# A change to a kernel

A Trainium2 kernel in Tile. Each change is traced through the code before it is run; then its result is given, and at the end why.

## The inputs

From the reference program:

~~~python
D_MODEL = 1024
BATCH = 1
SEQ = 512
DEPTH = 1
N_META = 16
GRID_W = 64
NA_WIN_ROWS = 8
NA_WIN_COLS = 16
NA_HEADS = 8
NA_HEAD_DIM = 64
NA_WIDTH = NA_HEADS * NA_HEAD_DIM
GLA_HEADS = 4
GLA_DK = 64
GLA_DV = 128
GLA_KW = GLA_HEADS * GLA_DK
GLA_VW = GLA_HEADS * GLA_DV
GLA_GATE_RANK = 16
GLA_GATE_TAU = 16.0
GLA_CHUNK = 64
MIX_WIDTH = NA_WIDTH + GLA_VW
IN_COLS = 3 * NA_WIDTH + 2 * GLA_KW + 2 * GLA_VW + 2 * GLA_GATE_RANK
D_FF = 2816
CONV_W = 3
RMS_EPS = 1e-6
N_HEADS = 8
HEAD_DIM = 64
ATTN_WIDTH = N_HEADS * HEAD_DIM
IDX_HEADS = 8
IDX_DIM = 64
TOPK_MAX = 256
Q_BLOCK = 128
CONV_CH = 512
CONV_WIDTH = 31
D_FF_2 = -(-8 * D_MODEL // (3 * 256)) * 256
N_MOD = 6
EPS = 1e-6
_drawn_inputs = setup_inputs
def setup_inputs(seed=0):
    out = dict(first_inputs(seed))
    for name, value in second_inputs(seed + 1).items():
        if name != "x":
            out[name + "_2"] = value
    return out
def setup_inputs(seed=0):
    import zlib
    import numpy as np
    out = dict(_drawn_inputs(seed))
    spreads = {}
    factors = {'ffn_conv_b': 3.201,
     'norm_mix_g_2': 8.0,
     'b_dw_2': 23.913,
     'conv_ln_g_2': 37.753,
     'conv_ln_b_2': 39.032,
     'norm_ffn_g_2': 8.0,
     'b_ada_2': 4.335,
     'norm_final_g_2': 7.697}
    for name, (base, spread) in spreads.items():
        noise = np.random.default_rng([zlib.crc32(name.encode()), seed]).standard_normal(out[name].shape)
        drawn = base * np.exp(spread * noise) if base else spread * noise
        out[name] = __import__('jax').numpy.asarray(drawn.astype(out[name].dtype))
    for name, factor in factors.items():
        out[name] = (out[name] * factor).astype(out[name].dtype)
    return out
~~~

## The kernel

This version passes the check below. Parts that the changes do not touch are left out, as marked.

~~~python
import numpy as np
import concourse.bass as bass
import concourse.bacc as bacc
import concourse.tile as tile
from concourse import mybir
from concourse.bass_utils import run_bass_kernel_spmd
F32 = mybir.dt.float32
F32R = mybir.dt.float32r
I32 = mybir.dt.int32
AF = mybir.ActivationFunctionType
OP = mybir.AluOpType
PSUM = bass.MemoryType.PSUM
D = 1024
FF = 2816
NF = FF // 128
NT = 37
NQ = 6
TILES = (2, 3, 0, 1)
NFI = 2
XA = 2
XB = 2
NLA = 6
WFI = 2
WLA = 5
URGENT = 3
LAZY = 0.2
RES_LAG = 0.5
BIG = 1.0e30
SENT = -3.0e38
# ... lines 30 to 42 stand in the diff
        ("conv_ln_g", 4), ("conv_ln_b", 4), ("norm_ffn_g_2", 8), ("b_ada", 48), ("c_2", 8), ("meta15", 8)]
VOFF = {}
_n = 0
# ... lines 46 to 49 left out
def stream_plan():
    u = []
    def fm(w, c0, n=128):
        u.append((w, "fm", (c0, n), 8 * n))
# ... lines 54 to 67 left out
    for k in range(8):
        u.append(("w_o", "mv", (k, 1, 0, 1024), 1024))
# ... lines 70 to 72 left out
    for k in range(NF):
        u.append(("w_ffn_out", "mv", (k, 1, 0, 1024), 1024))
# ... lines 75 to 105 left out
    for _, _, _, n in units:
# ... lines 107 to 111 left out
def pack(ins):
# ... lines 113 to 118 left out
    for (name, kind, a, n), (ld, off) in zip(units, where):
# ... lines 120 to 122 left out
        elif kind == "mv":
            k0, nk, c0, m = a
# ... lines 125 to 140 left out
    meta = np.asarray(ins["meta_tokens"])
# ... lines 142 to 147 left out
    row = np.stack([np.asarray(ins["norm_mix_post"])[0], np.asarray(ins["norm_ffn_post"])[0],
                    np.asarray(ins["norm_final_g_2"]), np.asarray(ins["norm_mix_pre"])[0],
                    np.asarray(ins["norm_ffn_pre"])[0]])
# ... lines 151 to 158 left out
    ident = np.eye(128, dtype=f)
    nam = np.zeros((3, 16, 48), f)
# ... lines 161 to 165 left out
        nam[v] = np.where(ok, 0.0, BIG)
    nam = np.tile(nam.transpose(1, 0, 2).reshape(16, 144), (8, 1))
# ... lines 168 to 174 left out
    same = (p[:, None] // 64) == (p[None, :] // 64)
# ... lines 176 to 182 left out
class Order:
    def __init__(self):
        self.clk = {"PE": 0.0, "DVE": 0.0, "ACT": 0.0, "POOL": 0.0, "DMA": 0.0}
        self.chain = 0.0
        self.last = "PE"
        self.threads = []
# ... lines 189 to 193 left out
        self.chain = t + (0.0 if e == "PE" else 0.125)
        self.last = e
    def now(self):
        return self.clk["PE"]
    def dma(self, n):
        self.clk["DMA"] = max(self.clk["DMA"], self.now()) + 0.00036 * n
        return self.clk["DMA"] + 2.0
    def spawn(self, gen, prio=1, bg=None):
        self.nspawn += 1
        self.threads.append([prio, self.nspawn, gen, 0.0, None, bg])
        self.threads.sort(key=lambda t: (t[0], t[1]))
    def signal(self, name):
        self.ev[name] = self.chain
    def until(self, *names):
        yield lambda: all(n in self.ev for n in names)
        yield max(self.ev[n] for n in names)
    def run(self):
        while self.threads:
            pick = None
            for th in self.threads:
                if th[4] is not None:
                    if not th[4]():
                        continue
                    th[4] = None
                if th[3] > self.now() or (th[5] is not None and self.clk["DVE"] > self.now() + th[5]):
                    continue
                pick = th
                break
# ... lines 222 to 227 stand in the diff
            self.chain = self.now()
            self.last = "PE"
            try:
# ... lines 231 to 233 left out
                elif r is not None:
                    pick[3] = r
            except StopIteration:
                self.threads.remove(pick)
def _n(ap):
    n = 1
    for s in ap.shape[1:]:
        n *= s
    return n
class Eng:
    def __init__(self, eng, name, order, cost):
        self._e, self._name, self._o, self._c = eng, name, order, cost
    def __getattr__(self, k):
        f = getattr(self._e, k)
        def g(*a, **kw):
            aps = [x for x in list(a) + list(kw.values()) if hasattr(x, "shape")]
            ns = [_n(x) for x in aps]
            psum = any(x.space == PSUM for x in aps)
            self._o.op(self._name, self._c(k, max(ns or [0]), psum, sum(hasattr(x, "shape") for x in list(a[2:]) + [kw.get("bias"), kw.get("scale")])))
# ... lines 253 to 270 left out
        self.pool, self.o, self.name, self.shape, self.n = pool, order, name, shape, n
        self.free = [0.0] * n
    def need(self, k=1):
        while True:
            if len(self.free) < k:
                yield lambda: len(self.free) >= k
            elif sorted(self.free)[k - 1] > self.o.now():
                yield sorted(self.free)[k - 1]
            else:
                return
    def get(self):
        t = min(self.free)
        self.free.remove(t)
        self.o.chain = max(self.o.chain, t)
        return self.pool.tile(self.shape, F32, name=self.name, tag=self.name, bufs=self.n)
    def put(self):
        self.free.append(self.o.chain)
class Halves:
    def __init__(self, tiles):
        self.tiles = tiles
# ... lines 291 to 294 left out
class Weights:
    RAWS = 4
    def __init__(self, nc, sb, S, V, order, wpk, t2):
        self.nc, self.sb, self.S, self.V, self.o, self.wpk, self.t2 = nc, sb, S, V, order, wpk, t2
# ... lines 299 to 310 left out
    def splitter(self):
        for u in range(len(self.units)):
# ... lines 313 to 316 left out
            src, ready = self.raws.pop(u)
            src = src[:, :n]
# ... lines 319 to 347 left out
    def free(self, u):
        self.parts.pop(u)
        if self.small.pop(u):
# ... lines 351 to 353 left out
def body(tc, A, dbg=None):
    nc = tc.nc
    with tc.tile_pool(name="sb", bufs=1) as sb, tc.tile_pool(name="ps", bufs=1, space=PSUM) as ps, \
            tc.tile_pool(name="dr", bufs=1, space=bass.MemoryType.DRAM) as dr:
        with tc.manual_schedule():
            _body(tc, nc, sb, ps, dr, A, dbg or (lambda n, ap: None))
def _body(tc, nc, sb, psp, dr, A, dbg):
    O = Order()
    V, S, G = Eng(nc.vector, "DVE", O, _dve), Eng(nc.scalar, "ACT", O, _act), Eng(nc.gpsimd, "POOL", O, _pool)
    T, Y, Q = nc.tensor, nc.sync, nc.gpsimd
    P1 = Slots(psp, O, "p1", [128, 512], 4)
    P2 = Slots(psp, O, "p2", [128, 1024], 2)
    AX = mybir.AxisListType.X
    def t2(name, dt=F32):
        return sb.tile([128, 544], dt, name=name, tag="t2", bufs=NT)
    W = Weights(nc, sb, S, V, O, A["wpk"], t2)
    def w4(name):
        return sb.tile([128, 1024], F32, name=name, tag="w4", bufs=4)
    def q4(name, dt=F32):
        return sb.tile([128, 4, 512], dt, name=name, tag="q4", bufs=NQ)
# ... lines 374 to 380 stand in the diff
            O.op("PE", 0.055)
        elif lhsT.dtype == F32:
            O.op("PE", max(0.214, n / 600.0 + 0.006))
        else:
            O.op("PE", max(0.107, n / 2400.0 + 0.002))
        T.matmul(out, lhsT=lhsT, rhs=rhs, start=start, stop=stop, skip_group_check=True)
# ... lines 387 to 391 left out
    cst = sb.tile([128, 528], F32, name="cst")
    vec = sb.tile([128, NVEC], F32, name="vec")
    gmask = sb.tile([128, 256], I32, name="gmask")
    ones = sb.tile([128, 128], F32, name="ones")
    mhalf = sb.tile([128, 4], F32, name="mhalf")
    jk = sb.tile([128, 512], mybir.dt.bfloat16, name="jk")
# ... lines 398 to 400 left out
    ident = C("ident")
    def late_const(name):
        o, n = CST[name]
        t = t2(name)
        Q.dma_start(t[:, :n], A["cst"][:, o:o + n])
        return t[:, :n]
    def vc(name, i=0, n=1):
        return vec[:, VOFF[name] + i:VOFF[name] + i + n]
    def hv(i):
# ... lines 410 to 415 stand in the diff
    def store_x(dst, x):
        for i in range(2):
            Y.dma_start(dst[:, hv(i)], x[i])
# ... lines 419 to 428 left out
    def row_rstd(src, P=128, ready=()):
        ss = sm("ss")
        for i in range(2):
            if ready:
                yield ready[i]
            S.activation(jk[:P], src[i][:P], AF.Square, scale=1.0 / 32, accum_out=ss[:P, i:i + 1])
# ... lines 435 to 439 left out
    def new_u():
        u["h"] = sb.tile([128, 8, 528], F32R, name="uh", tag="uh", bufs=1)
        u["l"] = sb.tile([128, 8, 528], F32R, name="ul", tag="ul", bufs=1)
    def pre(xt, P, c0, gain, shift, name, slots, ready=()):
# ... lines 444 to 446 left out
        for i in range(2):
            if shift is None:
                V.scalar_tensor_tensor(xs[i][:P], xt[i][:P], r, gain[:P, hv(i)], OP.mult, OP.mult)
# ... lines 450 to 504 left out
    until = O.until
# ... lines 506 to 535 left out
    def rbi(ap, r=8):
        return ap.rearrange("p (r b i) -> p r b i", r=r, b=4)
    def blocked(ap):
        return ap.rearrange("p (b r i) -> p r b i", r=8, b=4)
    vP, kT, qP = {}, {}, {}
    vPm = smw("vPm")
    qPm = smw("qPm")
    L = {}
# ... lines 544 to 564 left out
    def na_bias(n):
        j, b = na_units[n]
        for h in (2 * j, 2 * j + 1):
            if b == 0:
                r = t2("rpb")
                Q.dma_start(r[:, :384], A["rpbx"][h])
# ... lines 571 to 578 left out
            m = C("nam").rearrange("p (v b j) -> p v b j", v=3, b=3)[:, var, b0:b0 + nb].unsqueeze(2).to_broadcast([128, nb, 8, 16])
            G.tensor_tensor(t[:, 16:16 + 128 * nb].rearrange("p (b r j) -> p b r j", b=nb, r=8), m,
                            r[:, 128 * b0:128 * (b0 + nb)].rearrange("p (b r j) -> p b r j", b=nb, r=8), OP.subtract)
# ... lines 582 to 586 left out
            if b == 1:
                bias.pop(("r", h))
# ... lines 589 to 596 left out
    def na_unit(n):
# ... lines 598 to 601 left out
        nb = hi - lo
        w = 128 * nb
        k0, loc, met = (0, 16, 0) if lo == 0 else (16 + 128 * lo, 0, w)
# ... lines 605 to 614 stand in the diff
        for hp in range(2):
            mn = sm("mn")
            t = t2("sc")
            V.tensor_tensor_reduce(t[:, :w + 16], pss[hp][:, :w + 16], bias.pop((n, 2 * j + hp))[:, 16 - loc:32 - loc + w], 1.0, 3.0e38, OP.add, OP.min, mn[:, :1])
            P1.put()
            S.activation(t[:, :w + 16], t[:, :w + 16], AF.Exp, bias=mn[:, :1], scale=-1.0, accum_out=su[:, hp:hp + 1])
            sc.append(t)
# ... lines 622 to 624 left out
        for hp in range(2):
            V.tensor_scalar(sc[hp][:, :w + 16], sc[hp][:, :w + 16], ri[:, hp:hp + 1], None, op0=OP.mult)
        yield O.chain
        pT = []
        for hp in range(2):
            yield from P1.need()
            ps = P1.get()
            for c in range(nb):
                tr(ps[:, 128 * c:128 * c + 128], sc[hp][:, loc + 128 * c:loc + 128 * c + 128], ident)
            tr(ps[:16, 384:512], sc[hp][:, met:met + 16], ident)
            yield O.chain
            t = t2("pT")
            S.copy(t[:, :w], ps[:, :w])
            V.tensor_copy(t[:16, 384:512], ps[:16, 384:512])
            P1.put()
            pT.append(t)
            if hp == 0:
# ... lines 642 to 650 left out
        for c in range(nb + 1):
            for hp in range(2):
                h = 2 * j + hp
                d = slice(64 * hp, 64 * hp + 64)
                if c < nb:
                    mm(o[d], vB[:, lo + c, 64 * h:64 * h + 64], pT[hp][:, 128 * c:128 * c + 128], c == 0, False, hp)
                else:
                    mm(o[d], vM[:16, 64 * h:64 * h + 64], pT[hp][:16, 384:512], False, True, hp)
        L["on", j] += 1
        if L["on", j] == 4:
            if j == 0:
                L["OT"] = q4("OT")
# ... lines 663 to 668 stand in the diff
            if n > 2:
                yield from until(("na", n - 3))
# ... lines 671 to 673 left out
    m15 = sb.tile([128, 8], F32, name="m15")
    def na_meta():
        yield from until("kq0", "kq1", "kq2", "kq3", "vB")
        sc = smw("msc")
        scv = sc[:16].rearrange("p (j a k) -> p j a k", j=4, a=2)
        for hp in range(2):
            yield from P1.need()
# ... lines 681 to 687 stand in the diff
            V.tensor_tensor(scv[:, :, hp], v, mn[:16, :4].unsqueeze(2).to_broadcast([16, 4, 16]), OP.subtract)
            P1.put()
            yield None
        p = smw("mp")
        S.activation(p[:16], sc[:16], AF.Exp, scale=-1.0)
# ... lines 693 to 699 left out
        for h in range(8):
            tr(pt[:16, 16 * h:16 * h + 16], p[:16, 16 * h:16 * h + 16], ident[:16, :16])
        pT = smw("mpT")
# ... lines 703 to 707 left out
        for h in range(8):
            mm(o[:16, 64 * h:64 * h + 64], pT[:16, 16 * h:16 * h + 16], L["vM"][:16, 64 * h:64 * h + 64], True, True)
        om = t2("Om")
        V.tensor_tensor(om[:16, :512].rearrange("p (h d) -> p h d", h=8), o[:16].rearrange("p (h d) -> p h d", h=8),
                        r[:16, :8].unsqueeze(2).to_broadcast([16, 8, 64]), OP.mult)
# ... lines 713 to 720 left out
        for j in range(4):
            tr(pt[:, 16 * j:16 * j + 16], om[:16, 128 * j:128 * j + 128], ident[:16, :16])
        V.tensor_tensor(m15[:, 0:4], pt[:, :64].rearrange("p (j c) -> p j c", j=4)[:, :, 15], vc("na_out_gain", 0, 4), OP.mult)
        P1.put()
# ... lines 725 to 731 stand in the diff
            yield from P1.need()
            ps = P1.get()
            for j in range(4):
                tr(ps[:, 128 * j:128 * j + 128], OTt[:, j, 128 * t:128 * t + 128], ident)
# ... lines 736 to 743 left out
        for t in range(4):
            tr(rb[:, 128 * t:128 * t + 128], r[:, t:t + 1].to_broadcast([128, 128]), ident)
        yield O.chain
        for j in range(4):
# ... lines 748 to 751 left out
            O.spawn(split_mix(j, m, O.chain), 1)
            yield None
        O.signal("nm")
    def split_mix(k, m, ready):
# ... lines 756 to 758 left out
        S.copy(mh[k][:, :512], m[:, :512])
        yield O.chain
        V.tensor_tensor(ml[k][:, :512], m[:, :512], mh[k][:, :512].bitcast(F32), OP.subtract)
# ... lines 762 to 804 left out
    def gla_dec(d, p, y, reset):
# ... lines 806 to 811 left out
        rest = t2("rest")[:, :528]
# ... lines 813 to 828 left out
        S.activation(e, b, AF.Exp, scale=-t)
        S.activation(b, b, AF.Exp, scale=t)
        S.activation(rest, rest, AF.Exp, scale=t)
# ... lines 832 to 843 left out
    vt, ke, at, og = {}, {}, {}, {}
# ... lines 845 to 872 left out
    def gla_at():
        yield from until("dk00", "dk01", "dk10", "dk11")
        for t in (4, 0, 1, 2, 3):
# ... lines 876 to 879 left out
            for hh in range(2):
                yield from P1.need()
                ps = P1.get()
                sl = slice(64 * hh, 64 * hh + 64)
# ... lines 884 to 898 left out
    def gla_state():
        yield from until("ke", "vt", "nm")
        for d in range(2):
            L["st", d] = sb.tile([128, 16, 128], F32, name="st", tag="q4", bufs=NQ)
# ... lines 903 to 928 left out
    def gla_out(t):
# ... lines 930 to 933 left out
        for h in range(4):
            p, hh = divmod(h, 2)
            sl = slice(64 * hh, 64 * hh + 64)
# ... lines 937 to 1020 left out
    def tok_major(seq, get, need, done, order=(0, 1, 2, 3), extra=(0, 0), room=None, freed=None):
# ... lines 1022 to 1029 left out
        for n, (k, i, hs) in enumerate(seq):
# ... lines 1031 to 1051 left out
            for hf in hs:
                left[i, hf] -= 1
                if not left[i, hf]:
                    O.chain = O.now()
                    O.signal(("acc", i, hf))
                    if hf == 0:
                        O.spawn(done(i, t, acc[i]), 0)
    def row_tile(src):
        t = w4("row")
        Q.dma_start(t, src.to_broadcast([128, 1024]))
        return t
    def residual(i, acc, g, x, norm):
# ... lines 1064 to 1066 left out
        for hf in range(2):
            yield O.clk["DVE"] - RES_LAG
            y = t2("y")[:, :512]
            if norm:
                V.scalar_tensor_tensor(y, acc[hf], r, g[:, hv(hf)], OP.mult, OP.mult)
            else:
                V.tensor_tensor(y, acc[hf], g[:, hv(hf)], OP.mult)
# ... lines 1074 to 1076 left out
            ready.append(O.chain)
        return ready
    def p2_banks():
        yield from P2.need(2)
        a, b = P2.get(), P2.get()
        L["banks"] = [a[:, :512], a[:, 512:], b[:, :512], b[:, 512:]]
    def mat15():
        w0 = next(i for i, x in enumerate(W.units) if x[0] == "w_o")
        acc = [t2("acc15")[:, :512] for _ in range(2)]
        raw = {}
        def load(k):
            if k < 8:
# ... lines 1089 to 1096 stand in the diff
            yield ready[k]
            w = raw.pop(k)
            for hf in range(2):
                if k == 0:
                    V.tensor_scalar(acc[hf], w[:, hv(hf)], m15[:, 0:1], None, op0=OP.mult)
                else:
                    V.scalar_tensor_tensor(acc[hf], w[:, hv(hf)], m15[:, k:k + 1], acc[hf], OP.mult, OP.add)
            yield O.chain
            ready.append(load(k + 2))
        O.spawn(col15(acc), 0)
    def col15(acc15):
        c15 = sm("c15")
        for hf in range(2):
            yield from P1.need()
            ps = P1.get()
            for c in range(4):
                tr(ps[:, 128 * c:128 * c + 128], acc15[hf][:, 128 * c:128 * c + 128], ident)
# ... lines 1114 to 1116 left out
        def col_rstd(c):
# ... lines 1118 to 1124 left out
            mm(ps[:, 0:1], ones, s1[:, :1], True, True)
# ... lines 1126 to 1130 left out
        V.tensor_tensor(h15[:, :8], h15[:, :8], vc("meta15", 0, 8), OP.add)
        yield from col_rstd(h15[:, :8])
# ... lines 1133 to 1138 stand in the diff
    mod = sb.tile([128, 48], F32, name="mod")
    cact = sb.tile([128, 8], F32, name="cact")
    s1 = sb.tile([128, 16], F32, name="s1")
    def ada():
        order = (0, 1, 2, 3, 6, 7, 8, 9, 4, 5, 10, 11)
        wts = {}
        def load(n):
            if n < 48:
                wts[n] = w4("wada")
                Q.dma_start(wts[n], A["wada"][4 * order[n // 4] + n % 4])
        load(0)
        load(1)
        yield O.now() + 6.0
        yield from until("rows", "c15")
        for m, i in enumerate(order):
# ... lines 1154 to 1156 left out
            for k in range(8):
                if k % 2 == 0:
                    load(4 * m + k // 2 + 2)
                    wt = wts.pop(4 * m + k // 2)
                w = wt[:, hv(k % 2)]
# ... lines 1162 to 1165 left out
                yield max(O.chain, O.now() + ADA_GAP)
            O.spawn(ada_sum(m, i, a, O.chain), 0)
# ... lines 1168 to 1174 left out
        ps = P1.get()
# ... lines 1176 to 1192 left out
        for ps, c, o, n, left, right in segs:
# ... lines 1194 to 1197 left out
        for tap, ps, c, o in seam:
# ... lines 1199 to 1203 left out
    def ffn1():
# ... lines 1205 to 1228 left out
        for f in range(2, NF):
            pair = []
            for part in range(2):
# ... lines 1232 to 1238 left out
                P2.put()
                pair.append(t)
# ... lines 1241 to 1244 left out
    def gsplit():
        parts = L["parts"] = {}
        L["ahead"] = 3
        def ahead():
            for i in range(NF):
                yield lambda: len(parts) < L["ahead"] and i in gt
                h, l = t2("gh", F32R), t2("gl", F32R)
                src = gt.pop(i)
                O.chain = 0.0
                S.copy(h[:, :512], src[:, :512])
                V.tensor_tensor(l[:, :512], src[:, :512], h[:, :512].bitcast(F32), OP.subtract)
# ... lines 1256 to 1258 left out
        O.spawn(ahead(), 0)
    def tile_of(parts, t):
        return tuple(x[:, 128 * t:128 * t + 128] for x in parts)
    def ffn_out(done, first, halves=False):
        parts = L.pop("parts")
        L["ahead"] = 6
        seq = by_tiles(NF, first, NFI, NLA, halves)
        yield from tok_major(seq, lambda k, t: tile_of(parts[k], t), lambda k, t: (("x", k),), done,
                             extra=(len(seq) - 4 * NLA - 8, XA if first else 0), freed=parts.pop)
        for k in range(NF):
            EV.pop(("x", k))
    gates = [dr.tile([128, 512], F32, name="gd%d" % i) for i in range(16)]
    kT2, qT2, vt2, zc, qi, sel = {}, {}, {}, {}, {}, {}
    def proj512(evac, M=128, slots=P1):
        us = yield from W.take()
        yield from slots.need()
# ... lines 1275 to 1283 stand in the diff
        B = L.pop("banks")
        B[1], B[2] = B[2], B[1]
        us = []
        for i in range(4):
            us.append((yield from W.take()))
            yield from fm(us[i], [(B[i][:Ms[i], :256], 0, 256)], Ms[i])
            yield None
        yield from until("u2", "u3")
        for i in range(4):
            yield from fm(us[i], [(B[i][:Ms[i], 256:], 256, 256)], Ms[i])
            W.free(us[i])
            evacs[i](B[i])
            if i > 1:
                P2.put()
            yield None
    def to(dic, key, name, scale=None, sig=None):
        def f(ps):
            t = t2(name)
            if scale is None:
                S.copy(t[:, :512], ps)
            else:
                S.activation(t[:, :512], ps, AF.Copy, scale=scale)
            dic[key] = t
            if sig:
# ... lines 1308 to 1324 stand in the diff
            tr(pw[:, 8 * t:8 * t + 8], L["kiw"][64:72, 128 * t:128 * t + 128], ident[64:72, 64:72])
        V.tensor_scalar(wi, pw[:, :32], 8.0 ** -0.5, None, op0=OP.mult)
        P1.put()
        yield from until("qi0", "qi1", "qi2", "qi3")
        for t in (1, 2, 3):
            w = 128 * (t + 1)
            sc = t2("isc")
# ... lines 1332 to 1339 stand in the diff
                if j == 0:
                    V.tensor_scalar(sc[:, :w], r[:, :w], wi[:, 8 * t:8 * t + 1], None, op0=OP.mult)
# ... lines 1342 to 1344 left out
            V.tensor_tensor(sc[:, w - 128:w], sc[:, w - 128:w], C("caus"), OP.add)
            sel[t] = sc
# ... lines 1347 to 1354 stand in the diff
        for t in (1, 2, 3):
            yield from until("isc%d" % t)
# ... lines 1357 to 1362 left out
                yield None
            V.tensor_scalar(sc[:, :w], sc[:, :w], -2.0e38, BIG, op0=OP.is_gt, op1=OP.mult)
# ... lines 1365 to 1373 stand in the diff
        w = 128 * (t + 1)
        yield from until("sel%d" % t, "k2%d" % j, "q2%d" % j)
# ... lines 1376 to 1384 stand in the diff
            mn = sm("mn")
            s = t2("sc2")
            V.tensor_tensor_reduce(s[:, :w], pss[hp][:, :w], sel[t][:, :w], slopes[2 * j + hp], 3.0e38, OP.add, OP.min, mn[:, :1])
            P1.put()
            S.activation(s[:, :w], s[:, :w], AF.Exp, bias=mn[:, :1], scale=-1.0, accum_out=su[:, hp:hp + 1])
            sc.append(s)
# ... lines 1391 to 1393 left out
        for hp in range(2):
            S.activation(sc[hp][:, :w], sc[hp][:, :w], AF.Copy, scale=ri[:, hp:hp + 1])
        yield O.chain
        pT = []
        for hp in range(2):
            yield from P1.need()
            ps = P1.get()
            for c in range(t + 1):
                tr(ps[:, 128 * c:128 * c + 128], sc[hp][:, 128 * c:128 * c + 128], ident)
            o = t2("pT")
            S.copy(o[:, :w], ps[:, :w])
            P1.put()
            pT.append(o)
            if hp == 0:
# ... lines 1408 to 1415 left out
        for c in range(t + 1):
            for hp in range(2):
                h = 2 * j + hp
                mm(o[64 * hp:64 * hp + 64], vt2[c][:, 64 * h:64 * h + 64], pT[hp][:, 128 * c:128 * c + 128], c == 0, c == t, hp)
# ... lines 1420 to 1453 left out
    def conv_norm(t):
# ... lines 1455 to 1457 left out
        for j in range(4):
            tr(pt[:, 128 * j:128 * j + 128], cv[j][:, 128 * t:128 * t + 128], ident)
# ... lines 1460 to 1467 left out
        V.tensor_scalar(cn[t][:, :512], pt, mv[:, 0:1], r, op0=OP.subtract, op1=OP.mult)
        P1.put()
        O.signal("cn%d" % t)
    def conv_act(j):
# ... lines 1472 to 1474 left out
        for t in range(4):
            tr(pt[:, 128 * t:128 * t + 128], cn[t][:, 128 * j:128 * j + 128], ident)
        yield O.chain
        o = t2("cs")
        S.activation(o[:, :512], pt, AF.Silu, bias=vc("conv_ln_b", j), scale=vc("conv_ln_g", j))
        P1.put()
        ch[j], cl[j] = t2("ch", F32R), t2("cl", F32R)
        S.copy(ch[j][:, :512], o[:, :512])
        yield O.chain
        V.tensor_tensor(cl[j][:, :512], o[:, :512], ch[j][:, :512].bitcast(F32), OP.subtract)
        O.signal("conv%d" % j)
    Mx = {}
    def gate_load(i):
        if i < 16:
# ... lines 1489 to 1496 stand in the diff
            if c % 2 == 0:
                us = yield from W.take()
            if c == 8:
# ... lines 1500 to 1502 left out
                for d in (kT2, qT2, vt2, sel):
                    d.clear()
                yield from until("conv0", "conv1", "conv2", "conv3")
                cv.clear()
                cn.clear()
            src = (lambda k: (ch[k], cl[k])) if conv_part else (lambda k: (L["yh"][:, k], L["yl"][:, k]))
            gate_load(c + 2)
            g = L["g", c]
            S.activation(g[:, :512], g[:, :512], AF.Sigmoid)
            yield from P1.need()
            ps = P1.get()
            yield from fm(us, [(ps, 0, 512)], kt=4, src=src, off=128 * (c % 2), mw=256)
            V.tensor_tensor(g[:, :512], ps, g[:, :512], OP.mult)
            P1.put()
            if c % 2:
                W.free(us)
            yield O.chain if conv_part else None
            if conv_part:
                a, g = L.pop(("g", i)), L.pop(("g", c))
                G.tensor_tensor(g[:, :512], a[:, :512], g[:, :512], OP.add)
                h, l = t2("Mh", F32R), t2("Ml", F32R)
                S.copy(h[:, :512], g[:, :512])
                O.spawn(merge_low(i, h, l, g, O.chain), 0)
    def merge_low(i, h, l, g, ready):
        yield ready
        V.tensor_tensor(l[:, :512], g[:, :512], h[:, :512].bitcast(F32), OP.subtract)
# ... lines 1529 to 1531 left out
    def load_X(src, q):
        for t in range(4):
            X[t] = new_x()
            load_x(X[t], src[128 * t:128 * t + 128], q=q)
    def proj528(evac, M=128):
        us = yield from W.take()
        yield from P2.need()
        ps = P2.get()
        yield from fm(us, [(ps[:M, 240:512], 0, 272), (ps[:M, 512:768], 272, 256)], M)
        W.free(us)
        evac(ps)
        P2.put()
# ... lines 1544 to 1558 stand in the diff
    def keep(dic, key, name, sig, scale=None, M=128):
        def f(ps):
            t = t2(name)[:, :528]
            if scale is None:
                S.copy(t[:M], ps[:M, 240:768])
            else:
                S.activation(t[:M], ps[:M, 240:768], AF.Copy, scale=scale)
            dic[key] = t
            O.signal(sig)
# ... lines 1568 to 1570 left out
        def f(ps):
            sgm[j] = t2("sgm")
            S.activation(sgm[j][:, :512], ps, AF.Sigmoid)
        return f
    def ev_a(j):
        def f(ps):
            z = t2("zp")
            V.memset(z[:, 0:30], 0.0)
            V.tensor_tensor(z[:, 30:542], ps, sgm.pop(j)[:, :512], OP.mult)
            zc[j] = z
            O.signal("z%d" % j)
        return f
    def main():
# ... lines 1584 to 1586 left out
        B = L.pop("banks")
        us = []
        for i in range(4):
            us.append((yield from W.take()))
# ... lines 1591 to 1593 left out
        rows.clear()
        for i in range(4):
# ... lines 1596 to 1600 left out
            bt = blocked(t[:, :512])
            S.copy(bt[:, 0:4], rbi(B[i][:, 16:272], 4))
            S.copy(bt[:, 4:8], rbi(b[:, :256], 4))
            V.tensor_copy(vPm[:, 16 * i:16 * i + 16], B[i][:, 0:16])
            P1.put()
            if i % 2:
                P2.put()
            O.signal("v%d" % i)
# ... lines 1609 to 1614 stand in the diff
        O.spawn(na_thread(1), 2)
        O.spawn(na_meta(), 3)
        O.spawn(na_mix(), 1)
        O.spawn(gla_decay(), 2)
        O.spawn(gla_v(), 3)
        O.spawn(gla_ke(), 3)
        O.spawn(gla_at(), 4)
        O.spawn(gla_state(), 2)
        for t in (4,) + TILES:
            O.spawn(gla_out(t), 1)
# ... lines 1625 to 1629 left out
        O.spawn(mat15(), 1, bg=BG15)
# ... lines 1631 to 1643 left out
        rows["pre"] = row_tile(A["row"][4:5])
        load_X(A["x"], Q)
# ... lines 1646 to 1651 stand in the diff
                rows.clear()
                O.signal("rows")
# ... lines 1654 to 1663 left out
        yield from tok_major(seq, mixed, mixed_at, res0, order=TILES,
                             room=[("mix0",), ("mix0",), ("st",), ("gp0", "gp1", "gp2", "gp3")])
        dbg("#ffn1", None)
        S.activation(cact, vc("c_2", 0, 8), AF.Silu)
        O.spawn(ada(), -1, bg=BGLAG)
        yield from ffn1()
        dbg("#ffn out 1", None)
        O.signal("ada more")
        for n in ("u0", "u1", "u2", "u3"):
            EV.pop(n)
        for k in range(8):
            mh[k] = ml[k] = None
        g1 = row_tile(A["row"][1:2])
        def res1(i, t, acc):
# ... lines 1678 to 1681 left out
            yield from pre(X[t], 128, 128 * t, s1[:, 0:8], mod[:, 0:8], "u%d" % t, P2 if t < 2 else P1, ready)
            store_x(xdr[128 * t:128 * t + 128], X[t])
# ... lines 1684 to 1689 stand in the diff
        O.spawn(conv(1), -1, bg=BGLAG)
# ... lines 1691 to 1710 stand in the diff
        for n in range(4):
            us = yield from W.take()
            yield W.ready[us]
            wh, wl = W.parts[us]
            for kk in range(2):
                k = 2 * n + kk
                for t in range(4):
                    for i, (a, w) in enumerate(((u["h"], wh), (u["l"], wh), (u["h"], wl))):
                        mm(acc[t], a[:, k, 128 * t:128 * t + 128], w[:, hv(kk)], k == 0 and i == 0, k == 7 and i == 2)
                yield None
            W.free(us)
        for t in range(4):
            vt2[t] = t2("v2")
            S.copy(vt2[t][:, :512], acc[t])
            if t % 2:
                P2.put()
        O.signal("v2")
        dbg("#conv proj", None)
        O.spawn(at_thread(0), 1)
        O.spawn(at_thread(1), 1)
        for j in range(NU, 4):
            yield from proj512(ev_a(j), slots=P2)
# ... lines 1733 to 1738 stand in the diff
        yield from until(("g", 0, 0), ("g", 0, 1))
        g2 = row_tile(gdr[0:1])
        yield from merge()
        dbg("#w_out", None)
        load_X(xdr, Q)
        def res2(i, t, acc):
# ... lines 1745 to 1747 left out
            yield from pre(X[t], 128, 128 * t, s1[:, 8:16], mod[:, 24:32], "u%d" % t, P2 if t < 2 else P1, ready)
        yield from tok_major(by_tiles(8, 0, WFI, WLA), lambda k, t: tile_of(Mx[k], t), lambda k, t: (("x", k),), res2, extra=(0, XB))
        for k in range(8):
            EV.pop(("x", k))
        dbg("#ffn2", None)
        Mx.clear()
# ... lines 1754 to 1760 left out
        def ev_sb(f):
            def e(ps):
                t = hold.pop(f)
# ... lines 1764 to 1766 left out
        yield from half_start([ev_sa(0), ev_sb(0), ev_sa(1), ev_sb(1)], [128] * 4)
        W.EXTRA = 0
        for f in range(2, NF):
            if f == NF - 1:
                gsplit()
            yield from proj512(ev_sa(f))
            yield from proj512(ev_sb(f))
# ... lines 1774 to 1776 left out
        gf = row_tile(A["row"][2:3])
# ... lines 1778 to 1816 left out
~~~

## The check

Each version is built for the chip and then run in the instruction-level simulator with its race detector on. The run must end, and the outputs must be finite and agree with the reference within bounds. A version can fail by a data race, a semaphore race, a deadlock, NaN or inf, wrong values, a read of memory that it has not written, or a refusal by the build. The simulator fills memory that was never written with NaN and refuses most reads of bytes that still belong to an earlier tile. Tile gives a tile its slot at its first write; tiles of one tag take their slots in the order in which the code first writes them, while other ready work may be reordered; a deadlock over slots is found when the kernel is built.

## Change 1, to the kernel above

~~~diff
--- before.py
+++ after.py
@@ -30,13 +30,13 @@
 EPS = 1e-6
 GLA_TAU = 16.0
 ADA1 = 8
-BGLAG = 1.5
-BG15 = 1.0
-PACE = 1.2
-PACE2 = 0.8
+BGLAG = 1.6
+BG15 = 0.3
+PACE = 0.9
+PACE2 = 1.2
 PACE3 = 0.4
 WPRIO = 0.5
-NU = 2
+NU = 4
 ADA_GAP = 1.0
 _VEC = [("norm_mix_pre", 8), ("na_out_gain", 4), ("gbias", 4), ("gla_out_gain", 1), ("norm_mix_post", 8),
         ("norm_ffn_pre", 8), ("conv_w", 132), ("conv_b", 44), ("norm_mix_g_2", 8), ("w_dw", 124), ("b_dw", 4),
@@ -222,6 +222,10 @@
             if pick is None:
                 times = [max(th[3], 0.0 if th[5] is None else self.clk["DVE"] - th[5]) for th in self.threads if th[4] is None]
                 if not times:
+                    for th in self.threads:
+                        g=th[2]; st=[]
+                        while g is not None and hasattr(g,'gi_frame') and g.gi_frame: st.append((g.gi_code.co_name,g.gi_frame.f_lineno)); g=g.gi_yieldfrom
+                        print(th[0],th[3],st)
                     raise RuntimeError("every thread waits")
                 self.clk["PE"] = max(self.now(), min(times)) + 1e-6
                 continue
@@ -374,7 +378,7 @@
     def sm(name):
         return sb.tile([128, 16], F32, name=name, tag="sm", bufs=32)
     def smw(name):
-        return sb.tile([128, 128], F32, name=name, tag="smw", bufs=4)
+        return sb.tile([128, 128], F32, name=name, tag="smw", bufs=5)
     def mm(out, lhsT, rhs, start, stop, second=False):
         n = _n(rhs)
         if second:
@@ -410,6 +414,39 @@
         return slice(512 * i, 512 * i + 512)
     def new_x(name="x"):
         return [t2(name)[:, :512], t2(name)[:, :512]]
+    LO, HI = slice(0, 64), slice(64, 128)
+    def planes(ap):
+        return [ap] if len(ap.shape) < 4 else [ap[:, :, b] for b in range(ap.shape[2])]
+    def two_t2(wide):
+        if wide:
+            w = sb.tile([128, 1024], F32R, name="qw", tag="w4", bufs=4)
+            return [w[:, hv(0)], w[:, hv(1)]]
+        return [t2("qs", F32R) for _ in range(2)]
+    def split_q(src, scale, view, wide=False):
+        q = two_t2(wide)
+        def f(i):
+            return scale if isinstance(scale, float) else scale[i]
+        for t, i in zip(q, (LO, HI)):
+            S.activation(view(t[i]), src(i), AF.Copy, scale=f(i))
+        for t, i, o in zip(q, (LO, HI), (HI, LO)):
+            for a, b, c in zip(*map(planes, (view(t[o]), src(i), view(t[i].bitcast(F32))))):
+                V.scalar_tensor_tensor(a, b, f(i), c, OP.mult, OP.subtract)
+        return q
+    def split_k(src, views):
+        k = [t2("ks", F32R) for _ in range(2)]
+        l = t2("kl", F32R)
+        for view, src_ in zip(views, src):
+            for t, i in zip(k, (LO, HI)):
+                for o in (LO, HI):
+                    S.copy(view(t[o]), src_(i))
+            for t, i in zip(k, (LO, HI)):
+                for a, b, c in zip(*map(planes, (view(l[i]), src_(i), view(t[i].bitcast(F32))))):
+                    V.tensor_tensor(a, b, c, OP.subtract)
+        return k + [l]
+    def scores(ps, q, k, hp, qs, ks):
+        i = (LO, HI)[hp]
+        mm(ps, q[hp][:, qs], k[hp][:, ks], True, False)
+        mm(ps, q[hp][i, qs], k[2][i, ks], False, True)
     def load_x(x, src, P=128, q=Y):
         for i in range(2):
             q.dma_start(x[i][:P], src[:, hv(i)])
@@ -605,10 +642,8 @@
         sc, su = [], sm("su")
         pss = []
         for hp in range(2):
-            sl = slice(64 * hp, 64 * hp + 64)
             ps = P1.get()
-            q = qP[j][sl, 128 * b:128 * b + 128]
-            mm(ps[:, :w + 16], q, kT[j][sl, k0:k0 + w + 16], True, True)
+            scores(ps[:, :w + 16], qP[j], kT[j], hp, slice(128 * b, 128 * b + 128), slice(k0, k0 + w + 16))
             pss.append(ps)
         yield O.chain
         yield from until(("nb", n))
@@ -663,6 +698,7 @@
             S.copy(rbi(L["OT"][:, j]), L["o", j].rearrange("p (b r i) -> p r b i", b=4, r=8))
             P1.put()
             qP.pop(j)
+            kT.pop(j)
             O.signal("ot%d" % j)
     def na_thread(a):
         for n in range(a, 16, 2):
@@ -681,7 +717,7 @@
             ps = P1.get()
             for j in range(4):
                 sl = slice(64 * hp, 64 * hp + 64)
-                mm(ps[:16, 16 * j:16 * j + 16], qPm[sl, 16 * j:16 * j + 16], kT[j][sl, :16], True, True)
+                mm(ps[:16, 16 * j:16 * j + 16], qPm[sl, 16 * j:16 * j + 16], L["km"][sl, 16 * j:16 * j + 16], True, True)
             mn = sm("mn")
             v = ps[:16, :64].rearrange("p (h k) -> p h k", h=4)
             V.tensor_reduce(mn[:16, :4], v, axis=AX, op=OP.min)
@@ -725,7 +761,8 @@
         O.signal("nam")
     mh, ml = [None] * 8, [None] * 8
     def na_mix():
-        yield from until("ot0", "ot1", "ot2", "ot3")
+        yield from until("ot0", "ot1", "ot2", "ot3", "nam")
+        kT.clear()
         OTt = L["OT"]
         ss = sm("ss")
         for t in range(4):
@@ -1089,8 +1126,8 @@
                 raw[k] = w4("w15")
                 Q.dma_start(raw[k], A["wpk"][w0 + k])
                 return O.dma(4096)
+        yield from until("nam", "ot0", "ot1", "ot2", "ot3")
         ready = [load(0), load(1)]
-        yield from until("nam")
         for k in range(8):
             if k == 4:
                 yield from until("m15")
@@ -1133,6 +1170,7 @@
         u15 = sb.tile([128, 8, 2], F32, name="u15")
         V.memset(u15, 0.0)
         V.scalar_tensor_tensor(u15[:, :, 1:2], h15[:, :8].unsqueeze(2), L["r15"], vc("norm_ffn_pre", 0, 8).unsqueeze(2), OP.mult, OP.mult)
+        yield from until("new u")
         S.copy(u["h"][:, :, 0:2], u15)
         V.tensor_tensor(u["l"][:, :, 0:2], u15, u["h"][:, :, 0:2].bitcast(F32), OP.subtract)
         O.signal("c15")
@@ -1275,9 +1313,15 @@
         ps = slots.get()[:, :512]
         yield from fm(us, [(ps[:M], 0, 512)], M)
         W.free(us)
-        evac(ps)
+        rest = evac(ps)
+        if rest is None:
+            slots.put()
+        else:
+            O.spawn(ending(rest, slots), 0)
+        yield None
+    def ending(rest, slots):
+        yield from rest
         slots.put()
-        yield None
     def half_start(evacs, Ms):
         yield from until("u0", "u1")
         yield from p2_banks()
@@ -1308,17 +1352,50 @@
                 O.signal(sig)
         return f
     def ev_kiw(ps):
-        kiw = t2("kiw")
-        S.copy(kiw[:72, :512], ps[:72])
-        ki2 = t2("ki2")
-        Q.dma_start(ki2[0:64, :512], kiw[0:64, :512])
-        Q.dma_start(ki2[64:128, :512], kiw[0:64, :512])
-        L["kiw"], L["ki2"] = kiw, ki2
+        kiw = L["kiw"] = t2("kiw")
+        S.copy(kiw[64:72, :512], ps[64:72])
+        h, l = L["ki"] = t2("kih", F32R), t2("kil", F32R)
+        for o in (LO, HI):
+            S.copy(h[o, :512], ps[LO])
+        for o in (LO, HI):
+            V.tensor_tensor(l[o, :512], ps[LO], h[LO, :512].bitcast(F32), OP.subtract)
         O.signal("kiw")
+    def ev_q2(dic, j, scale, sig):
+        def f(ps):
+            dic[j] = split_q(lambda i: ps[i], scale, lambda t: t[:, :512])
+            O.signal(sig)
+        return f
+    def less_high(ps, neg, high):
+        for t, i in zip(high, (LO, HI)):
+            mm(ps, neg[i], t[i, :512], False, True)
+    def ev_q3(dic, j, scale, neg, sig, wide=False):
+        def f(ps):
+            q = dic[j] = two_t2(wide)
+            for t, i, c in zip(q, (LO, HI), scale):
+                S.activation(t[i, :512], ps[i], AF.Copy, scale=c)
+            yield O.chain
+            less_high(ps, neg, q)
+            for t, i, o, c in zip(q, (LO, HI), (HI, LO), scale):
+                S.activation(t[o, :512], ps[i], AF.Copy, scale=c)
+            O.signal(sig)
+        return f
+    def ev_k3(j):
+        def f(ps):
+            k = [t2("ks", F32R) for _ in range(2)]
+            for t, i in zip(k, (LO, HI)):
+                S.copy(t[i, :512], ps[i])
+            yield O.chain
+            less_high(ps, L["neg"], k)
+            for t, i, o in zip(k, (LO, HI), (HI, LO)):
+                S.copy(t[o, :512], t[i, :512])
+            l = t2("kl", F32R)
+            S.copy(l[:, :512], ps)
+            kT2[j] = k + [l]
+            O.signal("k2%d" % j)
+        return f
     wi = sb.tile([128, 32], F32, name="wi")
     def index():
         yield from until("kiw")
-        yield O.now() + 3.0
         yield from P1.need()
         pw = P1.get()
         for t in range(4):
@@ -1332,8 +1409,8 @@
             for j in range(8):
                 yield from P1.need()
                 ps = P1.get()
-                sl = slice(64 * (j % 2), 64 * (j % 2) + 64)
-                mm(ps[:, :w], qi[j // 2][sl, 128 * t:128 * t + 128], L["ki2"][sl, :w], True, True)
+                h, l = L["ki"]
+                scores(ps[:, :w], qi[j // 2], (h, h, l), j % 2, slice(128 * t, 128 * t + 128), slice(0, w))
                 r = t2("ir")
                 S.activation(r[:, :w], ps[:, :w], AF.Relu, scale=0.125)
                 P1.put()
@@ -1347,8 +1424,8 @@
             O.signal("isc%d" % t)
         qi.clear()
         L.pop("kiw")
-        L.pop("ki2")
     def topk():
+        yield from until("isc1")
         sel[0] = t2("isc")
         V.tensor_tensor(sel[0][:, :128], C("ncaus"), L["dist"][:, :128], OP.add)
         O.signal("sel0")
@@ -1365,9 +1442,6 @@
             V.tensor_tensor(sc[:, :w], sc[:, :w], L["dist"][:, :w], OP.add)
             O.signal("sel%d" % t)
     slopes = [2.0 ** -(h + 1) for h in range(8)]
-    qsc = sb.tile([128, 4], F32, name="qsc")
-    for h in range(8):
-        V.memset(qsc[64 * (h % 2):64 * (h % 2) + 64, h // 2:h // 2 + 1], -0.125 / slopes[h])
     at_units = [(t, j) for t in range(4) for j in range(4)]
     def at_unit(n):
         t, j = at_units[n]
@@ -1376,9 +1450,8 @@
         yield from P1.need(2)
         pss, sc, su = [], [], sm("su")
         for hp in range(2):
-            sl = slice(64 * hp, 64 * hp + 64)
             ps = P1.get()
-            mm(ps[:, :w], qT2[j][sl, 128 * t:128 * t + 128], kT2[j][sl, :w], True, True)
+            scores(ps[:, :w], qT2[j], kT2[j], hp, slice(128 * t, 128 * t + 128), slice(0, w))
             pss.append(ps)
         yield O.chain
         for hp in range(2):
@@ -1489,8 +1562,6 @@
             t = L["g", i] = t2("ga")
             Q.dma_start(t[:, :512], gates[i])
     def merge():
-        gate_load(0)
-        gate_load(1)
         yield from until("y0", "y1", "y2", "y3")
         for c in range(16):
             i, conv_part = c % 8, c // 8
@@ -1544,15 +1615,16 @@
         yield None
     def ev_k(j):
         def f(ps):
-            kT[j] = t2("kT")
-            S.copy(blocked(kT[j][:, 16:528]), rbi(ps[:, 256:768]))
-            for c in (0, 528):
-                V.tensor_copy(kT[j][:, c:c + 16], ps[:, 240:256])
+            meta = ps[:, 240:256]
+            kT[j] = split_k([lambda i: rbi(ps[i, 256:768]), lambda i: meta[i].unsqueeze(1).to_broadcast([64, 2, 16])],
+                            [lambda t: blocked(t[:, 16:528]), lambda t: ends(t)])
+            V.tensor_copy(L["km"][:, 16 * j:16 * j + 16], meta)
         return f
+    def ends(t):
+        return t[:, 0:544].rearrange("p (a b) -> p a b", b=16)[:, 0:34:33]
     def ev_q(j):
         def f(ps):
-            qP[j] = t2("qP")
-            S.activation(blocked(qP[j][:, :512]), rbi(ps[:, 256:768]), AF.Copy, scale=-0.125)
+            qP[j] = split_q(lambda i: rbi(ps[i, 256:768]), -0.125, lambda t: blocked(t[:, :512]), True)
             V.tensor_scalar(qPm[:, 16 * j:16 * j + 16], ps[:, 240:256], -0.125, None, op0=OP.mult)
             O.signal("kq%d" % j)
         return f
@@ -1609,6 +1681,7 @@
             yield None
         for name in ("um", "u0", "u1", "u2", "u3"):
             EV.pop(name)
+        L["km"] = smw("km")
         O.spawn(v_blocks(), 1)
         O.spawn(na_biases(), 0)
         O.spawn(na_thread(0), 2)
@@ -1646,6 +1719,7 @@
         def res0(i, t, acc):
             if i == 0:
                 new_u()
+                O.signal("new u")
             ready = yield from residual(i, acc, rows["post"], X[t], True)
             yield from pre(X[t], 128, 2 + 128 * t, rows["pre"], None, "u%d" % t, P2 if i < 2 else P1, ready)
             if i == 3:
@@ -1684,6 +1758,14 @@
         yield from ffn_out(res1, 1)
         dbg("#in proj 2", None)
         L["dist"] = late_const("dist")
+        for j in [None] + list(range(4)):
+            n = sb.tile([128, 128], F32R, name="neg", tag="smw", bufs=5)
+            L["neg" if j is None else ("neg", j)] = n
+            if j is None:
+                S.activation(n, ident, AF.Copy, scale=-1.0)
+            else:
+                for i in range(2):
+                    S.activation(n[(LO, HI)[i]], ident[(LO, HI)[i]], AF.Copy, scale=8.0 * slopes[2 * j + i])
         O.spawn(index(), 1)
         O.spawn(topk(), -2, bg=BGLAG)
         O.spawn(conv(0), -1, bg=BGLAG)
@@ -1691,20 +1773,20 @@
         for i in range(4):
             O.spawn(conv_norm(i), 2)
             O.spawn(conv_act(i), 2)
-        yield from half_start([ev_kiw] + [to(qi, j, "qi", sig="qi%d" % j) for j in range(3)], [72, 128, 128, 128])
+        yield from half_start([ev_kiw] + [ev_q2(qi, j, 1.0, "qi%d" % j) for j in range(3)], [72, 128, 128, 128])
         O.signal("late")
         W.EXTRA = 0
         for n in ("u0", "u1", "u2", "u3"):
             EV.pop(n)
-        yield from proj512(to(qi, 3, "qi", sig="qi3"))
+        yield from proj512(ev_q3(qi, 3, (1.0, 1.0), L["neg"], "qi3"), slots=P2)
         for j in range(4):
             yield from proj512(ev_g(j))
         for j in range(NU):
             yield from proj512(ev_a(j))
         for j in range(4):
-            yield from proj512(to(kT2, j, "kT2", sig="k2%d" % j))
+            yield from proj512(ev_k3(j))
         for j in range(4):
-            yield from proj512(to(qT2, j, "qT2", qsc[:, j:j + 1], sig="q2%d" % j))
+            yield from proj512(ev_q3(qT2, j, [-0.125 / slopes[2 * j + i] for i in range(2)], L["neg", j], "q2%d" % j, True))
         yield from p2_banks()
         acc = L.pop("banks")
         W.RING = NQ - 2
@@ -1733,6 +1815,8 @@
         dbg("#gates", None)
         for i in range(16):
             tmp = {}
+            if i > 13:
+                gate_load(i - 14)
             yield from proj512(to(tmp, 0, "graw"), slots=P2)
             Q.dma_start(gates[i], tmp[0][:, :512])
         dbg("#merge", None)
~~~

### Trace

1. The hunks, in order.
- Constants: pacing, and `NU` from 2 to 4.
- `run`: a print before the raise.
- `smw`: bufs 4 to 5.
- New `split_q`, `split_k`, `two_t2` (tags t2, w4) and `scores`, two matmuls into one PSUM region.
- `na_unit` calls `scores`; `kT.pop(j)`.
- `na_meta` reads `L["km"]`; `na_mix` and `mat15` wait longer; `col15` waits for "new u".
- `proj512`: the slot may be put back later, by `ending`.
- `ev_kiw` rewritten; new `ev_q2`, `ev_q3`, `ev_k3`, `less_high`.
- `index` and `at_unit` call `scores`; `topk` waits for "isc1"; `qsc` removed.
- `gate_load(0)` and `gate_load(1)` move into the gates loop.
- `ev_k` and `ev_q` split their output; five `neg` tiles on tag smw.

2. Arithmetic of `scores`. For hp 0, `q[0]` holds q-high on partitions 0:64 and q-low on 64:128. `split_k` copies head 0's high into both halves of `k[0]`. The first matmul, K=128, gives (qh+ql)·kh. The second, `q[hp][i, qs]` against `k[2][i, ks]`, adds qh·kl. For hp 1, `q[1]` has the high on 64:128 and `l[HI]` holds head 1's low. Only ql·kl is dropped, a second-order term.

3. Who writes what `scores` reads? `split_k` writes columns 16:528 through `blocked`. `ends` views 544 columns as 34 groups of 16 and takes 0:34:33, groups 0 and 33, which are columns 0:16 and 528:544. All three tiles are covered on 128 partitions. With lo=0 the read is 0:w+16; otherwise it is 16+128·lo up to 32+128·hi, at most 544 for hi=4. `L["km"]` is created before the k projections and filled 16 columns per j in `ev_k`, ahead of "kq%d".

4. `index`. `kiw[64:72]` is written and only `L["kiw"][64:72, ...]` is read. `h` and `l` are written on both halves from `ps[LO]`; the bank was written on `[:72]`. With `(h, h, l)`, hp 1 reads `l[HI]`, written on the second trip of `for o`. Scale 1.0 in `ev_q2` is a float, so `f(i)` returns it.

5. Operands with shifted partitions. `V.scalar_tensor_tensor(a, b, f(i), c, ...)` writes `t[o]` from PSUM `ps[i]` and SBUF `t[i]`. There is one SBUF input and one PSUM input, and the scalar is an immediate. The Trainium skill, "VectorE: DVE Perf Modes", says the back end refuses only differing start partitions among SBUF inputs, and the hang needs two SBUF inputs in different quadrants. Neither applies. Whether ScalarE may write partitions 64:128 from 0:64 the Trainium skill does not say; this stays open.

6. `less_high` values. For i=LO, `neg[LO]` is [64,128], −1 at (p,p), so the output on partitions 0:64 gets −high and partitions 64:128 get zero. For i=HI, `ident[64:128]` has ones at columns 64:128, so only partitions 64:128 change. `start` is False and `fm` set the bits over `ps[:128, :512]`, so both add. In `ev_q3` the high is c·x with c = −0.125/slope and neg = 8·slope; the product is −x, so PSUM holds the residual, which is scaled by c again. Head 0: c = −0.25, neg = 4, product −1. Head 7: c = −32, neg = 1/32. The values are right and exact in powers of two.

7. The slot under `ending`. `evac(ps)` on a generator function returns the generator, `ending` runs it at priority 0, and `slots.put()` follows the last read. `ev_q2` is a plain function, as `half_start` needs. `dic[j]` is set before the signal that its readers wait on.

8. Neighbours on TensorE in `less_high`. The loop `for t, i in zip(high, (LO, HI)): mm(ps, neg[i], t[i, :512], False, True)` issues two matmuls with nothing between them. The first has both operands at partitions 0:64, K=64, row position 0. The second has both at 64:128, row position 64. Both write `ps`, 128 partitions by 512 columns, one bank, all four quadrants. Are they ordered? The Trainium skill, "TensorE: Matmul & The Clock Gate", says matmuls in distinct row groups run concurrently, starting about 4 ns apart; start and end are in program order, but the spans overlap. The Trainium skill, "PSUM — Partial Sum Buffer", says different row tiles cannot access one bank at the same time, that software must synchronise them, and that two such writes in one tiling mode raise the collision error. Tile gives two TensorE instructions queue order only, which does not suffice across row tiles. No reader of `ps` and no wait stands between the two calls, so no line closes this. It is a PSUM bank conflict, and each 512-column write overlaps the other almost fully.

9. Where is it met? First at `proj512(ev_q3(qi, 3, (1.0, 1.0), L["neg"], "qi3"), slots=P2)`, on the first bank of a P2 tile. Then four times in `ev_k3` and four times in `ev_q3` for `qT2`: nine pairs. No `yield` separates the two `mm` calls, so the pair is adjacent under every pacing.

10. Does `scores` have the same fault? Its first matmul uses all 128 rows and its second a 64-row subset of the same rows, into one bank. The row groups overlap, so they are not two disjoint row tiles. In `na_unit` and `at_unit`, the K=64 matmul of hp 0 is followed by hp 1's K=128 matmul into another `P1.get()` tile, a different bank.

11. Slots and space. Tag smw grows by 512 bytes per partition; the total cannot be formed from the printed lines. The five `neg` tiles fill all five smw slots after the first layer's `vPm`, `qPm`, `km`, `msc`, `mp` and `mpT` are read out. In `na_meta`, `vPm`, `qPm`, `km`, `sc` and `p` make five, and `mpT` takes a slot that `vPm` or `qPm` frees. On t2, second layer: `kT2` 12, `qi` 8, `ki` 2, `kiw`, `dist`, `zc` 4, `sel` up to 4 make 32 of 37 at worst, before `sgm` and weight parts. `qT2` takes all four w4 slots until the last four `at_unit` calls, which free them one by one. Whether this cycles depends on `Weights` and `conv`, whose lines are left out.

12. Moved waits. `gate_load(0)` at i=14 reads `gates[0]`, stored at i=0, a tracked DRAM tile. `merge` finds `L["g", 0]` and `L["g", 1]` set. "new u" makes `col15` write the new `u` tiles after `new_u()`. With `NU = 4`, `range(NU, 4)` is empty and all four `ev_a` follow the four `ev_g`. The removed `qsc` has no reader left.

13. Weighing. Values, coverage and VectorE operands close in steps 2 to 7. A slot deadlock or a refusal at build would come earlier, but both are only possible. The pair in `less_high` is present on every schedule: two 64-row tiles writing one bank, unordered. The forecast is that the build succeeds and the run stops on a PSUM bank conflict at the "qi3" projection.

Verdict before the run: it fails with a data race (chance of passing: 30 in 100).

### Result

The version failed with a data race.

~~~text
PsumBankConflict: PSUM bank conflict (core 0): PE WRITE(p2_7903) and the earlier PE WRITE(p2_7903) both use PSUM bank 4, partitions 0-31, and nothing orders them: the earlier instruction is PE instruction #5036 and engine PE is only synchronized with PE instructions through #5026. PSUM collision: two Tensor Engine matmuls from different row tiles (stationary operands at SBUF partitions 0 and 64, tiling mode 64x128) write the same PSUM bank quadrant (partitions 0-127 and 0-127) without ordering. The PE array runs different row tiles of one tiling mode concurrently; on trn2 this is NRT error 1004 (PSUM_COLLISION) at 4 or more fp32 columns per matmul and silently wrong sums at 1-2 columns.
Prior Instruction I-7947 :  PE Matmult wait:S[Activation_49]>=528 out=[dt.float32@p2_7903_set:[[1024, 128], [1, 512]]] in=[dt.float32r@qs_7930_set:[[544, 64], [1, 512]], dt.float32r@neg_7516_set:[[128, 64], [1, 128]]] start_tensor_calc=False stop_tensor_calc=True tile_size=(64, 128) tile_position=(0, 0) 
Current Instruction I-7948 :  PE Matmult out=[dt.float32@p2_7903_set:[[1024, 128], [1, 512]]] in=[dt.float32r@qs_7931_set+34816:[[544, 64], [1, 512]], dt.float32r@neg_7516_set+8192:[[128, 64], [1, 128]]] start_tensor_calc=False stop_tensor_calc=True tile_size=(64, 128) tile_position=(64, 0)  update:S[PE_49]+=11
~~~

## Trying a fix

Step 8 found this fault. I-7947 and I-7948 are the two calls in `less_high` at "qi3": `neg_7516` with `qs_7930`, then with `qs_7931`, row positions 0 and 64, both writing `p2_7903`, bank 4. A repair must subtract both highs in one 128-row matmul.

~~~diff
--- before.py
+++ after.py
@@ -1367,6 +1367,5 @@
         return f
     def less_high(ps, neg, high):
-        for t, i in zip(high, (LO, HI)):
-            mm(ps, neg[i], t[i, :512], False, True)
+        mm(ps, neg, high[0][:, :512], False, True)
     def ev_q3(dic, j, scale, neg, sig, wide=False):
         def f(ps):
@@ -1374,4 +1373,5 @@
             for t, i, c in zip(q, (LO, HI), scale):
                 S.activation(t[i, :512], ps[i], AF.Copy, scale=c)
+            S.activation(q[0][HI, :512], ps[HI], AF.Copy, scale=scale[1])
             yield O.chain
             less_high(ps, neg, q)
@@ -1385,4 +1385,5 @@
             for t, i in zip(k, (LO, HI)):
                 S.copy(t[i, :512], ps[i])
+            S.copy(k[0][HI, :512], ps[HI])
             yield O.chain
             less_high(ps, L["neg"], k)
~~~

The first tile briefly holds both highs, so the diagonal `neg` subtracts both in one matmul with a single row tile. Its upper half is then overwritten with the value it needs, after the matmul's read, which Tile tracks. No tile is added, and all nine uses are mended. The added ScalarE operation shifts the pacing. A slot cycle over t2 or w4, or a later fault never reached before, remains the main risk. Chance of passing: 72 in 100.

The patched version passed the check.

The run confirms that the build, the order and the output values hold; the patched version was not run on a chip. The patch cures the fault: one 128-row matmul replaces the two row tiles at all nine uses. The try's sentence that a repair must use one 128-row matmul is too strong: a wait that holds the second 64-row matmul until the first has completed would order the two writes as well. It gives up only the overlap of those two matmuls and adds one ScalarE copy per use. The added lines in `ev_q3` and `ev_k3` were run together, so neither is proven alone. No other printed line needs the same mend.

## Why change 1 failed

The Trainium skill, "PSUM — Partial Sum Buffer", gives the rule that steps 8 and 9 apply: different row tiles of one tiling mode must not write one bank quadrant unordered. Queue order between the two matmuls does not supply that order. Before the change, the 64-row matmuls in `na_unit` and `at_unit` were protected by a separate `P1.get()` tile per `hp`. The fault is real on a trn2 chip: at 4 or more columns per matmul, and these have 512, it raises `PSUM_COLLISION`, status 1004.

The trace in hindsight. Steps 8 and 9 decided it and hold; nine pairs (1 + 4 + 4) recounts. The doubts of steps 5 and 11 are settled by the pass of the patched version: the build accepted the partition-shifted ScalarE copies and found no slot cycle or lack of space. Step 10 argued from overlapping row groups. The patched version leaves `scores` as it was and passed in both layers, which settles the checker only. Step 11 rested on left-out lines, as it said, and step 6 on the unprinted `fm`. The count of 32 t2 tiles "at worst" in step 11 is not an upper bound: it leaves out the four `vt2` tiles and scratch tiles such as `ir`. The arithmetic of step 6, now done by one matmul with the same `neg` diagonals, agrees with the reference within the bounds.

To carry over. When a change issues matmuls from different row tiles of one tiling mode, here 64-row pieces whose operands start at partitions 0 and 64, check whether they write the same PSUM bank quadrant with nothing but queue order between them; a 128-column stationary slice writes all four quadrants.
